# A change to a kernel

A Trainium2 kernel in Tile. Each change is traced through the code before it is run; then its result is given, and at the end why.

## The inputs

From the reference program:

~~~python
D_MODEL = 1024
BATCH = 1
SEQ = 512
DEPTH = 1
N_META = 16
CONV_WIDTH = D_MODEL
CONV_KERNEL = 31
RWKV_HEAD = 64
RWKV_HEADS = D_MODEL // RWKV_HEAD
RWKV_WIDTH = RWKV_HEADS * RWKV_HEAD
DECAY_LORA = 64
ICLR_LORA = 64
GATE_LORA = 160
D_FF = 2816
FFN_KERNEL = 3
ALPHA = (2.0 * DEPTH) ** 0.25
BETA = (8.0 * DEPTH) ** -0.25
LN_EPS = 1e-5
GN_EPS = 64e-5
N_RWKV_COLS = 3 * RWKV_WIDTH + DECAY_LORA + ICLR_LORA + GATE_LORA
N_IN = 2 * CONV_WIDTH + N_RWKV_COLS + 2 * D_MODEL
kernel_name = "hybrid_conformer_rwkv7_gated_deepnorm"
_first_inputs = setup_inputs
_narrow_inputs = setup_inputs
~~~

The reference program's inputs, by name, type and shape:

~~~text
x: float32 [1, 512, 1024]
meta_tokens: float32 [16, 1024]
ln_in_g: float32 [1024]
ln_in_b: float32 [1024]
w_in: float32 [1, 1024, 7456]
b_gate: float32 [1, 2048]
conv_dw: float32 [1, 31, 1024]
conv_dw_b: float32 [1, 1024]
conv_ln_g: float32 [1, 1024]
conv_ln_b: float32 [1, 1024]
w_conv_out: float32 [1, 1024, 1024]
rwkv_mu: float32 [1, 3360]
w0: float32 [1, 1024]
w_decay_up: float32 [1, 64, 1024]
a0: float32 [1, 1024]
a_up: float32 [1, 64, 1024]
g_up: float32 [1, 160, 1024]
k_k: float32 [1, 1024]
k_a: float32 [1, 1024]
r_k: float32 [1, 16, 64]
lnx_g: float32 [1, 1024]
lnx_b: float32 [1, 1024]
w_rwkv_out: float32 [1, 1024, 1024]
w_o: float32 [1, 1024, 1024]
ln1_g: float32 [1, 1024]
ln1_b: float32 [1, 1024]
ffn_up: float32 [1, 1024, 5632]
ffn_dw: float32 [1, 3, 5632]
ffn_down: float32 [1, 2816, 1024]
ln2_g: float32 [1, 1024]
ln2_b: float32 [1, 1024]
~~~

## The kernel

This version passes the check below.

~~~python
from contextlib import ExitStack, nullcontext
from itertools import chain as chain_
import numpy as np
import concourse.bass as bass
import concourse.tile as tile
from concourse import mybir
from concourse.masks import make_identity
from concourse._compat import with_exitstack
F32 = mybir.dt.float32
F32R = mybir.dt.float32r
AF = mybir.ActivationFunctionType
ALU = mybir.AluOpType
PSUM = bass.MemoryType.PSUM
DRAM = bass.MemoryType.DRAM
P = 128
D = 1024
NK = D // P
SEQ = 512
NMETA = 16
T = SEQ + NMETA
HD = 64
NH = 16
NCH = 9
OFF = 64 - NMETA
DFF = 2816
NF = DFF // P
KC = 31
Q0 = 14
NQ = T - Q0
HALF = ((0, 272), (272, 528))
QH = ((14, 272), (272, 528))
C_RW = 2048
C_R, C_K, C_V = C_RW, C_RW + 1024, C_RW + 2048
C_LORA = C_RW + 3072
C_GA = C_LORA + 288
C_GB = C_GA + 1024
ALPHA = 2.0 ** 0.25
LN_EPS = 1e-5
GN_EPS = 64e-5
EXPM05 = float(np.exp(-0.5))
BACK = 3000
NKEEP = 6
GW = 132
SCHEDULE = ("G0 K0 P0 T0 G1 S01 K1 P1 C0 K2 F0 G2 S12 K3 P2 C1 G3 F1 K4 S23 G4 P3 C2 F2 A S34 K5 P4 C3 F3 G5 S4 A "
            "T5 K6 P5 G6 C4 F4 S56 P6 C5 K7 F5 G7 S67 A A A P7 C6 F6 S7 A A C7 A A N A A A A A A A F7")
@with_exitstack
def hybrid_block(ctx: ExitStack, tc: tile.TileContext, a, out, dbg=None):
    nc = tc.nc
    V, S, G, TE = nc.vector, nc.scalar, nc.gpsimd, nc.tensor
    def dump(name, ap):
        if dbg is not None and name in dbg:
            nc.sync.dma_start(out=dbg[name], in_=ap)
    def pool(stack, name, side, **kw):
        return stack.enter_context(tc.tile_pool(name=name, bufs=1, side=side, reuse_waits="tile", **kw))
    front = tc.high_priority
    def back():
        return tc.high_priority(offset=-BACK)
    def behind(ins, first, why):
        tc.add_manual_dep(ins.ins, first.ins.name, mybir.DependencyInfo(mybir.DependencyClass.NoSync,
                                                                mybir.DependencyReason.DATA), reason=why)
    cp = pool(ctx, "const", "left")
    dr = ctx.enter_context(tc.tile_pool(name="scratch", bufs=1, space=DRAM))
    ctx_w, ctx_h, ctx_ps = ExitStack(), ExitStack(), ExitStack()
    wp = pool(ctx_w, "weights", "left")
    hp = pool(ctx_h, "hpool", "left")
    psp = pool(ctx_ps, "ps", "left", space=PSUM)
    def bank(tag, bufs):
        return psp.tile([P, 512], F32, name="ps_" + tag, tag=tag, bufs=bufs)
    gbank = lambda: bank("g", 3)
    xbank = lambda: bank("x", 2)
    abank = lambda: bank("a", 2)
    mbank = lambda: bank("m", 1)
    ident = cp.tile([P, P], F32, name="ident")
    make_identity(nc, ident)
    eps_ln = cp.tile([P, 1], F32, name="eps_ln")
    G.memset(eps_ln, LN_EPS)
    eps_gn = cp.tile([P, 1], F32, name="eps_gn")
    G.memset(eps_gn, GN_EPS)
    ones_d = cp.tile([P, P], F32, name="ones_d")
    G.memset(ones_d, 1.0 / D)
    bones = cp.tile([P, P], F32, name="bones")
    G.memset(bones, 0.0)
    G.memset(bones[0:64, 0:64], 1.0)
    G.memset(bones[64:128, 64:128], 1.0)
    e2 = cp.tile([P, 2], F32, name="e2")
    G.memset(e2, 0.0)
    G.memset(e2[0:64, 0:1], 1.0)
    G.memset(e2[64:128, 1:2], 1.0)
    cmask = cp.tile([P, P], F32, name="cmask")
    G.memset(cmask, 1.0)
    for r0 in (0, 64):
        G.affine_select(out=cmask[r0:r0 + 64, 0:64], in_=cmask[r0:r0 + 64, 0:64], pattern=[[1, 64]],
                        compare_op=ALU.is_gt, fill=0.0, base=0, channel_multiplier=-1)
        G.affine_select(out=cmask[r0:r0 + 64, 64:128], in_=cmask[r0:r0 + 64, 64:128], pattern=[[1, 64]],
                        compare_op=ALU.is_ge, fill=0.0, base=0, channel_multiplier=-1)
    smask = cp.tile([P, NCH, 65], F32, name="smask")
    G.memset(smask, 1.0)
    G.memset(smask[:, :, 0:1], 0.0)
    w0_init = cp.tile([32, 16], F32, name="w0_init")
    V.tensor_tensor(out=w0_init, in0=ident[0:32, 0:16], in1=ident[0:32, 16:32], op=ALU.add)
    prm = cp.tile([P, 128 + 27 + 31 * 8 + 3 * 44], F32, name="prm")
    names = ["w0", "a0", "k_k", "k_a", "r_k", "lnx_g", "lnx_b", "conv_dw_b",
             "conv_ln_g", "conv_ln_b", "ln1_g", "ln1_b"]
    col = {n: 43 + 8 * i for i, n in enumerate(names)}
    C_MU, C_BG, C_CW, C_FW = 16, 139, 155, 155 + 248
    hhi = hp.tile([P, NK, T], F32R, name="hhi")
    hlo = hp.tile([P, NK, T], F32R, name="hlo")
    def pcol(c, j=0, n=1):
        return prm[:, c + j:c + j + n]
    def par(name, j):
        return prm[:, col[name] + j:col[name] + j + 1]
    def split(dst_hi, dst_lo, src, hi_engine="s"):
        if hi_engine == "s":
            S.copy(out=dst_hi, in_=src)
        else:
            V.tensor_copy(out=dst_hi, in_=src)
        V.tensor_tensor(out=dst_lo, in0=src, in1=dst_hi.bitcast(F32), op=ALU.subtract)
    def wsplit(raw_ap, shape, wpool, after=None, bufs=2):
        wpool = wpool or wp
        with nullcontext() if after is not None else front():
            raw = wp.tile(shape, F32, name="wr", tag="wr", bufs=2)
            load = nc.sync.dma_start(out=raw, in_=raw_ap)
            if after is not None:
                behind(load, after, "weights behind the input")
            hi = wpool.tile(shape, F32R, name="wh", tag="wh", bufs=bufs)
            lo = wpool.tile(shape, F32R, name="wl", tag="wl", bufs=bufs)
            split(hi, lo, raw)
        return hi, lo
    def wload(dram, c0, wpool=None, after=None, bufs=2):
        return wsplit(dram[:, c0:c0 + P].rearrange("(k p) n -> p k n", p=P), [P, NK, P], wpool, after, bufs)
    def gemm(ps, w, xh, xl, sl, nk=NK):
        wh, wl = w
        for k in range(nk):
            TE.matmul(ps, wh[:, k, :], xh(k, sl), start=(k == 0), stop=False)
            TE.matmul(ps, wl[:, k, :], xh(k, sl), start=False, stop=False)
            TE.matmul(ps, wh[:, k, :], xl(k, sl), start=False, stop=(k == nk - 1))
    hh = lambda k, sl: hhi[:, k, sl]
    hl = lambda k, sl: hlo[:, k, sl]
    w_in = a["w_in"][0]
    drv = cp.tile([P, 8 * 7 + 27 + 248 + 16 + 120], F32, name="drv")
    D_NKK, D_HKK, D_HKA, D_FKA, D_HW0, D_HA0 = (8 * i for i in range(6))
    D_OMU, D_HCW, D_HBG, D_SCW = 56, 83, 331, 347
    def dcol(c, j=0, n=1):
        return drv[:, c + j:c + j + n]
    def derive(dst, src, n, mul, add=0.0):
        V.tensor_scalar(out=drv[:, dst:dst + n], in0=prm[:, src:src + n], scalar1=mul, scalar2=add,
                        op0=ALU.mult, op1=ALU.add)
    ctx_a1, ctx_a2 = ExitStack(), ExitStack()
    sp = pool(ctx_a2, "scan", "left")
    c_dr = dr.tile([NK, P, NQ], F32, name="c_dr")
    o_dr = dr.tile([NK, P, NQ], F32, name="o_dr")
    g_dr = dr.tile([2 * NK, P, NQ], F32, name="g_dr")
    ya_dr = dr.tile([NK, P, NQ], F32, name="ya_dr")
    def shifted_half(dst, off, w, mi, hf, rows=P):
        t0, t1 = HALF[hf]
        if hf == 0:
            G.memset(dst[:, 0:off + 1], 0.0)
        pt = gbank()
        n = t1 - t0
        gemm(pt[:, :n], w, hh, hl, slice(t0, t1))
        m = n if t1 < T else n - 1
        with front():
            S.activation(out=dst[:rows, off + t0 + 1:off + t0 + 1 + m], in_=pt[:rows, :m], func=AF.Copy,
                         scale=prm[:rows, C_MU + mi:C_MU + mi + 1])
            V.scalar_tensor_tensor(out=dst[:rows, off + t0:off + t1], in0=pt[:rows, :n],
                                   scalar=drv[:rows, D_OMU + mi:D_OMU + mi + 1],
                                   in1=dst[:rows, off + t0:off + t1], op0=ALU.mult, op1=ALU.add)
    def shifted_gemm(dst, off, w, mi, rows=P):
        for hf in range(2):
            shifted_half(dst, off, w, mi, hf, rows)
    lwp = sp.tile([P, T], F32R, name="lwp")
    lap = sp.tile([P, T], F32R, name="lap")
    lg0h = sp.tile([P, T], F32R, name="lg0h")
    lg0l = sp.tile([P, T], F32R, name="lg0l")
    lg1p = sp.tile([96, T], F32R, name="lg1p")
    ctx_l = ExitStack()
    lp = pool(ctx_l, "lora", "right")
    lx = lp.tile([P, T], F32, name="lx")
    lg0 = lp.tile([P, T], F32, name="lg0")
    lg1 = lp.tile([32, T], F32, name="lg1")
    with tc.tile_pool(name="start", bufs=1, side="right", reuse_waits="tile") as st:
        prow = [st.tile([P, P], F32, name=f"prow{i}") for i in range(6)]
        with front():
            xt = []
            for i in range(5):
                n = NMETA if i == 0 else P
                x_t = st.tile([P, D], F32, name=f"x_t{i}")
                src = a["meta_tokens"] if i == 0 else a["x"][0, (i - 1) * P:i * P, :]
                xdma = nc.sync.dma_start(out=x_t[:n], in_=src)
                xt.append((x_t, n))
            vec = lambda n: (a[n] if len(a[n].shape) == 1 else a[n][0]).rearrange("(r p) -> r p", p=P)
            mu = a["rwkv_mu"][0]
            nc.scalar.dma_start(out=prow[0][0:8, :], in_=vec("ln_in_g"))
            nc.scalar.dma_start(out=prow[0][8:16, :], in_=vec("ln_in_b"))
            nc.scalar.dma_start(out=prow[0][16:42, :], in_=mu[0:3328].rearrange("(r p) -> r p", p=P))
            nc.scalar.dma_start(out=prow[0][42:43, 0:32], in_=mu[3328:3360].rearrange("(r p) -> r p", p=32))
            nc.scalar.dma_start(out=prow[0][42:43, 32:128], in_=mu[3232:3328].rearrange("(r p) -> r p", p=96))
        for i, n in enumerate(names):
            src = a[n][0].rearrange("(r q) n -> r (q n)", q=2) if n == "r_k" else vec(n)
            G.dma_start(out=prow[1][8 * i:8 * i + 8, :], in_=src)
        G.dma_start(out=prow[1][96:112, :], in_=vec("b_gate"))
        cw = a["conv_dw"][0].rearrange("j (c p) -> (j c) p", p=P)
        G.dma_start(out=prow[2], in_=cw[0:128])
        G.dma_start(out=prow[3][0:120, :], in_=cw[128:248])
        fw = a["ffn_dw"][0].rearrange("j (c p) -> (j c) p", p=P)
        G.dma_start(out=prow[4][0:88, :], in_=fw[0:88])
        G.dma_start(out=prow[5][0:44, :], in_=fw[88:132])
        def load_params(i, c0, n):
            pt = mbank()
            TE.transpose(pt[:, 0:n], prow[i][0:n, :], ident[0:n, 0:n])
            V.tensor_copy(out=prm[:, c0:c0 + n], in_=pt[:, 0:n])
        def norm(x_t, n):
            stt = st.tile([P, 2, 6], F32, name="stt", bufs=5)
            for i in range(2):
                V.bn_stats(out=stt[:n, i, :], in_=x_t[:n, 512 * i:512 * i + 512])
            mv = st.tile([P, 2], F32, name="mv", bufs=5)
            V.bn_aggr(out=mv[:n], in_=stt[:n])
            rs = st.tile([P, 1], F32, name="rs", bufs=5)
            S.activation(out=rs[:n], in_=mv[:n, 1:2], func=AF.Sqrt, bias=eps_ln[:n])
            V.reciprocal(out=rs[:n], in_=rs[:n])
            V.tensor_scalar(out=x_t[:n], in0=x_t[:n], scalar1=mv[:n, 0:1], scalar2=rs[:n],
                            op0=ALU.subtract, op1=ALU.mult)
        def to_channels(hf):
            t0, t1 = HALF[hf]
            for c in range(NK):
                pt = gbank()
                cols = 0
                for x_t, n in xt[0:3] if hf == 0 else xt[3:5]:
                    TE.transpose(pt[:, cols:cols + n], x_t[0:n, c * P:(c + 1) * P], ident[0:n, 0:n])
                    cols += n
                hf_t = st.tile([P, 272], F32, name="hf_t", bufs=3)
                S.activation(out=hf_t[:, :cols], in_=pt[:, :cols], func=AF.Identity,
                             scale=prm[:, c:c + 1], bias=prm[:, 8 + c:9 + c])
                split(hhi[:, c, t0:t1], hlo[:, c, t0:t1], hf_t[:, :cols], "v")
        with front():
            for x_t, n in xt[0:3]:
                norm(x_t, n)
            load_params(0, 0, 43)
            to_channels(0)
        for x_t, n in xt[3:5]:
            norm(x_t, n)
        derive(D_OMU, C_MU, 27, -1.0, 1.0)
        lora = ((lx, P), (lg0, P), (lg1, 32))
        wl_ = [wload(w_in, C_LORA + P * i, after=xdma) for i in range(2)]
        for i in range(2):
            shifted_half(lora[i][0], 0, wl_[i], 24 + i, 0)
        to_channels(1)
        for i in range(2):
            shifted_half(lora[i][0], 0, wl_[i], 24 + i, 1)
        shifted_gemm(lg1, 0, wload(w_in, C_LORA + 2 * P), 26, 32)
        c0 = 43
        for i, n in ((1, 112), (2, 128), (3, 120), (4, 88), (5, 44)):
            load_params(i, c0, n)
            c0 += n
        dump("hhi", hhi.bitcast(F32))
        dump("hlo", hlo.bitcast(F32))
    derive(D_NKK, col["k_k"], 8, -1.0)
    derive(D_HKK, col["k_k"], 8, 0.5)
    derive(D_HKA, col["k_a"], 8, 0.5)
    derive(D_FKA, col["k_a"], 8, -0.5, 1.0)
    derive(D_HW0, col["w0"], 8, 0.5)
    derive(D_HA0, col["a0"], 8, 0.5)
    derive(D_HCW, C_CW, 248, 0.5)
    derive(D_HBG, C_BG, 16, 0.5)
    taps = drv[:, D_HCW:D_HCW + 240].rearrange("p (j two c) -> p j two c", two=2, c=8)
    V.tensor_tensor(out=drv[:, D_SCW:D_SCW + 120].rearrange("p (j c) -> p j c", c=8), in0=taps[:, :, 0, :],
                    in1=taps[:, :, 1, :], op=ALU.add)
    S.activation(out=lx[0:64, :], in_=lx[0:64, :], func=AF.Tanh)
    S.copy(out=lwp[0:64, :], in_=lx[0:64, :])
    V.tensor_tensor(out=lwp[64:128, :], in0=lx[0:64, :], in1=lwp[0:64, :].bitcast(F32), op=ALU.subtract)
    S.copy(out=lap[64:128, :], in_=lx[64:128, :])
    V.tensor_tensor(out=lap[0:64, :], in0=lx[64:128, :], in1=lap[64:128, :].bitcast(F32), op=ALU.subtract)
    for t_ in (lg0, lg1):
        S.activation(out=t_, in_=t_, func=AF.Tanh, scale=0.5)
        V.tensor_scalar(out=t_, in0=t_, scalar1=0.5, scalar2=0.5, op0=ALU.mult, op1=ALU.add)
    split(lg0h, lg0l, lg0)
    for r0 in (0, 32):
        S.copy(out=lg1p[r0:r0 + 32, :], in_=lg1)
    V.tensor_tensor(out=lg1p[64:96, :], in0=lg1, in1=lg1p[0:32, :].bitcast(F32), op=ALU.subtract)
    ctx_l.close()
    wul = [sp.tile([P, 2, P], F32R, name=f"wul{i}") for i in range(2)]
    for t_ in wul:
        G.memset(t_.bitcast(F32), 0.0)
    ra = pool(ctx_a1, "proj", "right")
    def rkv(p):
        k = ra.tile([P, OFF + T], F32, name="k", bufs=2)
        v = ra.tile([P, 64 + OFF + T], F32, name="v", bufs=2)
        r = ra.tile([P, OFF + T], F32, name="r", bufs=2)
        for i, (dst, c, off) in enumerate(((k, C_K, OFF), (v, C_V, OFF + 64), (r, C_R, OFF))):
            shifted_gemm(dst, off, wload(w_in, c + P * p), p + (8, 16, 0)[i])
        return r, k, v
    def prep(p, r, k, v):
        wur = ra.tile([P, 2, P], F32, name="wur", bufs=1)
        for i, n in enumerate(("w_decay_up", "a_up")):
            for r0 in (0, 64):
                nc.sync.dma_start(out=wur[r0:r0 + 64, i, :], in_=a[n][0, :, P * p:P * p + P])
        wuh = ra.tile([P, 2, P], F32R, name="wuh", bufs=1)
        wl_p = wul[p % 2]
        S.copy(out=wuh, in_=wur)
        for i, rw in enumerate((slice(0, 64), slice(64, 128))):
            G.tensor_tensor(out=wl_p[rw, i, :], in0=wur[rw, i, :], in1=wuh[rw, i, :].bitcast(F32), op=ALU.subtract)
        E = ra.tile([P, NCH, 65], F32, name="E")
        cum = ra.tile([P, NCH, 65], F32, name="cum")
        Ei = ra.tile([P, NCH, 65], F32, name="Ei")
        th = ra.tile([P, OFF + T], F32, name="th")
        G.memset(E, 0.0)
        G.memset(th[:, 0:OFF], 0.0)
        for hf, (t0, t1) in enumerate(HALF):
            n = t1 - t0
            pt = abank()
            TE.matmul(pt[:, :n], wuh[:, 0, :], lwp[:, t0:t1], start=True, stop=False)
            TE.matmul(pt[:, :n], wl_p[:, 0, :], lwp[:, t0:t1], start=False, stop=True)
            if hf == 0:
                S.activation(out=E[:, 0, 65 - NMETA:65], in_=pt[:, 0:NMETA], func=AF.Tanh, scale=0.5,
                             bias=dcol(D_HW0, p))
                S.activation(out=E[:, 1:5, 1:65], in_=pt[:, NMETA:272].rearrange("p (c t) -> p c t", t=64),
                             func=AF.Tanh, scale=0.5, bias=dcol(D_HW0, p))
            else:
                S.activation(out=E[:, 5:9, 1:65], in_=pt[:, 0:256].rearrange("p (c t) -> p c t", t=64),
                             func=AF.Tanh, scale=0.5, bias=dcol(D_HW0, p))
            pt = abank()
            TE.matmul(pt[:, :n], wuh[:, 1, :], lap[:, t0:t1], start=True, stop=False)
            TE.matmul(pt[:, :n], wl_p[:, 1, :], lap[:, t0:t1], start=False, stop=True)
            S.activation(out=th[:, OFF + t0:OFF + t1], in_=pt[:, :n], func=AF.Tanh, scale=0.5,
                         bias=dcol(D_HA0, p))
        V.tensor_scalar(out=E[:, :, 1:65], in0=E[:, :, 1:65], scalar1=-0.5 * EXPM05, scalar2=-0.5 * EXPM05,
                        op0=ALU.mult, op1=ALU.add)
        V.tensor_tensor_scan(out=cum.rearrange("p c t -> p (c t)"), data0=smask.rearrange("p c t -> p (c t)"),
                             data1=E.rearrange("p c t -> p (c t)"), initial=0.0, op0=ALU.mult, op1=ALU.add)
        S.activation(out=E, in_=cum, func=AF.Exp)
        S.activation(out=Ei, in_=cum, func=AF.Exp, scale=-1.0)
        lc = sp.tile([P, NCH], F32, name="lc", bufs=2)
        V.tensor_copy(out=lc, in_=E[:, :, 64])
        AR = sp.tile([P, NCH, P], F32, name="AR", bufs=2)
        BK = ra.tile([P, NCH, P], F32, name="BK", bufs=1)
        c3 = lambda x: x.rearrange("p (c t) -> p c t", t=64)
        r3, k3, th3 = c3(r), c3(k), c3(th)
        V.scalar_tensor_tensor(out=AR[:, :, 0:64], in0=k3, scalar=dcol(D_NKK, p), in1=E[:, :, 0:64],
                               op0=ALU.mult, op1=ALU.mult)
        V.tensor_tensor(out=AR[:, :, 64:128], in0=r3, in1=E[:, :, 1:65], op=ALU.mult)
        V.scalar_tensor_tensor(out=BK[:, :, 0:64], in0=th3, scalar=1.0, in1=k3, op0=ALU.add, op1=ALU.mult)
        V.scalar_tensor_tensor(out=BK[:, :, 0:64], in0=BK[:, :, 0:64], scalar=dcol(D_HKK, p),
                               in1=Ei[:, :, 1:65], op0=ALU.mult, op1=ALU.mult)
        sq = ra.tile([P, 640], F32, name="sq", tag="tmp", bufs=2)[:, 0:OFF + T]
        S.activation(out=sq, in_=k, func=AF.Square, scale=par("k_k", p))
        S.activation(out=th, in_=th, func=AF.Identity, scale=dcol(D_HKA, p), bias=dcol(D_FKA, p))
        V.tensor_tensor(out=BK[:, :, 64:128], in0=k3, in1=th3, op=ALU.mult)
        rk = ra.tile([P, 640], F32, name="rk", tag="tmp", bufs=2)[:, 0:OFF + T]
        V.scalar_tensor_tensor(out=c3(rk), in0=r3, scalar=par("r_k", p), in1=BK[:, :, 64:128],
                               op0=ALU.mult, op1=ALU.mult)
        V.tensor_tensor(out=BK[:, :, 64:128], in0=BK[:, :, 64:128], in1=Ei[:, :, 1:65], op=ALU.mult)
        pm = mbank()
        toks = [(0, 66)] + [(64 + P * i, 64 + P * i + P) for i in range(4)]
        for i, (t0, t1) in enumerate(toks):
            TE.matmul(pm[0:t1 - t0, 2 * i:2 * i + 2], sq[:, t0:t1], e2, start=True, stop=True)
        nsc = ra.tile([P, 5, 2], F32, name="nsc", bufs=2)
        V.tensor_scalar(out=nsc[0:66, 0, :], in0=pm[0:66, 0:2], scalar1=1e-24, scalar2=None, op0=ALU.max)
        V.tensor_scalar(out=nsc[:, 1:5, :], in0=pm[:, 2:10].rearrange("p (c h) -> p c h", h=2),
                        scalar1=1e-24, scalar2=None, op0=ALU.max)
        V.reciprocal(out=nsc[0:66, 0, :], in_=nsc[0:66, 0, :])
        V.reciprocal(out=nsc[:, 1:5, :], in_=nsc[:, 1:5, :])
        nsb = ra.tile([P, 640], F32, name="nsb", tag="tmp", bufs=2).rearrange("p (c h n) -> p c h n", h=2, n=HD)
        S.copy(out=nsb[0:66, 0], in_=nsc[0:66, 0, :].unsqueeze(2).broadcast_to([66, 2, HD]))
        S.copy(out=nsb[:, 1:5], in_=nsc[:, 1:5, :].unsqueeze(3).broadcast_to([P, 4, 2, HD]))
        for g0, g1, c0, c1 in ((0, 3, 0, 5), (3, 5, 5, NCH)):
            pt = abank()
            for i in range(g0, g1):
                t0, t1 = toks[i]
                TE.transpose(pt[:, t0 - 64 * c0:t1 - 64 * c0], nsb[0:t1 - t0, i].rearrange("p h n -> p (h n)"),
                             ident[0:t1 - t0, 0:t1 - t0])
            V.tensor_tensor(out=BK[:, c0:c1, 0:64], in0=BK[:, c0:c1, 0:64],
                            in1=pt[:, 0:64 * (c1 - c0)].rearrange("p (c t) -> p c t", t=64), op=ALU.mult)
        bv = sp.tile([P, NQ], F32, name="bv", bufs=2)
        for t0, t1 in QH:
            pt = abank()
            n = t1 - t0
            TE.matmul(pt[:, :n], bones, rk[:, OFF + t0:OFF + t1], start=True, stop=True)
            V.tensor_tensor(out=bv[:, t0 - Q0:t1 - Q0], in0=pt[:, :n], in1=v[:, 64 + OFF + t0:64 + OFF + t1],
                            op=ALU.mult)
        Gt = sp.tile([P, 2, NCH, GW], F32, name="Gt", bufs=2)
        G.memset(Gt.rearrange("p h c (two x) -> p (h c two) x", two=2)[:, :, 64:66], 0.0)
        for c0, c1 in ((0, 1), (1, 5), (5, 9)):
            pts = [abank(), abank()]
            for c in range(c0, c1):
                for h in range(2):
                    o = pts[h][:, P * (c - c0):P * (c - c0 + 1)]
                    TE.matmul(o, BK[64 * h:64 * h + 64, c, :], AR[64 * h:64 * h + 64, c, :], start=True, stop=True)
            for h in range(2):
                V.tensor_tensor(out=Gt[:, h, c0:c1, :].rearrange("p c (two x) -> p c two x", two=2)[:, :, :, 0:64],
                                in0=pts[h][:, 0:P * (c1 - c0)].rearrange("p (c two t) -> p c two t", two=2, t=64),
                                in1=cmask.rearrange("p (two t) -> p two t", two=2).unsqueeze(1).broadcast_to(
                                    [P, c1 - c0, 2, 64]), op=ALU.mult)
        G.tensor_tensor(out=AR[:, 1:NCH, :], in0=AR[:, 1:NCH, :],
                        in1=lc[:, 0:NCH - 1].unsqueeze(2).broadcast_to([P, NCH - 1, P]), op=ALU.mult)
        BT = sp.tile([P, NCH, P], F32, name="BT", bufs=2)
        UV = sp.tile([P, NCH, P], F32, name="UV", bufs=2)
        G.memset(UV[0:64], 0.0)
        for c0, c1 in ((0, 1), (1, 5), (5, 9)):
            pt = abank()
            for c in range(c0, c1):
                TE.transpose(pt[:, P * (c - c0):P * (c - c0 + 1)], BK[:, c, :], ident)
            S.copy(out=BT[:, c0:c1, :], in_=pt[:, 0:P * (c1 - c0)].rearrange("p (c x) -> p c x", x=P))
            pt = abank()
            for c in range(c0, c1):
                TE.transpose(pt[:, P * (c - c0):P * (c - c0 + 1)], v[:, 64 * c:64 * c + P], ident)
            S.copy(out=UV[64:128, c0:c1, :], in_=pt[64:128, 0:P * (c1 - c0)].rearrange("p (c x) -> p c x", x=P))
        return dict(p=p, AR=AR, G=Gt, BT=BT, UV=UV, lc=lc, bv=bv)
    a21 = sp.tile([P, 4, P], F32, name="a21")
    t22 = sp.tile([P, 4, P], F32, name="t22")
    G.memset(a21, 0.0)
    G.memset(t22, 0.0)
    def solve(pr, extra=()):
        Gt = pr["G"]
        dA = dr.tile([2, 16, 32, 32], F32, name="dA", bufs=2)
        dB = dr.tile([16, 32, 32], F32, name="dB", bufs=2)
        dA0 = dr.tile([2, 16, 16], F32, name="dA0", bufs=2)
        dT = dr.tile([2, 16, 32, 32], F32, name="dT", bufs=2)
        dT0 = dr.tile([32, 16], F32, name="dT0", bufs=2)
        blk = [slice(0, 32), slice(32, 64)]
        for h in range(2):
            hc = slice(8 * h, 8 * h + 8)
            for b in range(2):
                nc.sync.dma_start(out=dA[b, hc].rearrange("c s t -> s c t"), in_=Gt[blk[b], h, 1:9, blk[b]])
            nc.scalar.dma_start(out=dB[hc].rearrange("c s t -> s c t"), in_=Gt[blk[0], h, 1:9, blk[1]])
        G.dma_start(out=dA0.rearrange("h s t -> s h t"), in_=Gt[OFF:64, :, 0, OFF:64])
        L = sp.tile([P, 32, 32], F32, name="L")
        W = sp.tile([P, 8, 32], F32, name="W")
        L0 = sp.tile([32, 16, 16], F32, name="L0")
        W0 = sp.tile([32, 16], F32, name="W0")
        a21s = sp.tile([P, 4, 32], F32, name="a21s", tag="s22", bufs=2)
        for q in range(4):
            nc.sync.dma_start(out=L[32 * q:32 * q + 32].rearrange("p s t -> p (s t)"),
                              in_=dA.rearrange("b c s t -> (b c) (s t)"))
        nc.scalar.dma_start(out=a21s, in_=dB.rearrange("(u i) s t -> (i s) u t", i=4))
        for h in range(2):
            G.dma_start(out=L0[16 * h:16 * h + 16].rearrange("p s t -> p (s t)"),
                        in_=dA0[h].rearrange("s t -> (s t)").unsqueeze(0).broadcast_to([16, 256]))
        for i in range(4):
            S.copy(out=a21[32 * i:32 * i + 32, :, 32 * i:32 * i + 32], in_=a21s[32 * i:32 * i + 32])
        G.memset(W, 0.0)
        w_flat = W.rearrange("p j t -> p (j t)")
        for q in range(4):
            G.memset(w_flat[32 * q:32 * q + 32, q:q + 36 * 7 + 1:36], 1.0)
        G.tensor_copy(out=W0, in_=w0_init)
        tmp = sp.tile([P, 96], F32, name="stmp")
        def step(s):
            nj, m = s // 4 + 1, 31 - s
            tv = tmp[:, 0:nj * m].rearrange("p (j t) -> p j t", t=m)
            yield V.tensor_tensor(out=tv, in0=L[:, s, s + 1:32].unsqueeze(1).broadcast_to([P, nj, m]),
                                  in1=W[:, 0:nj, s:s + 1].broadcast_to([P, nj, m]), op=ALU.mult)
            yield V.tensor_tensor(out=W[:, 0:nj, s + 1:32], in0=W[:, 0:nj, s + 1:32], in1=tv, op=ALU.add)
        def small():
            for s in range(15):
                yield V.scalar_tensor_tensor(out=W0[:, s + 1:16], in0=L0[:, s, s + 1:16], scalar=W0[:, s:s + 1],
                                             in1=W0[:, s + 1:16], op0=ALU.mult, op1=ALU.add)
        between, prev = chain_(small(), extra), None
        for s in range(31):
            for ins in step(s):
                if prev is not None:
                    behind(ins, prev, "work between dependent steps")
                prev = next(between, None)
        for _ in between:
            pass
        G.dma_start(out=dT0, in_=W0)
        for q in range(4):
            (nc.sync, nc.scalar)[q % 2].dma_start(out=dT.rearrange("b c j t -> (b c) j t")[:, q::4, :],
                                                  in_=W[32 * q:32 * q + 32])
        return dT, dT0
    def merge(pr, dT, dT0):
        Gt = pr["G"]
        blk = [slice(0, 32), slice(32, 64)]
        t11 = sp.tile([P, 4, 32], F32, name="t11")
        t22s = sp.tile([P, 4, 32], F32, name="t22s", tag="s22", bufs=2)
        nc.sync.dma_start(out=t11, in_=dT[0].rearrange("(u i) j t -> (i j) u t", i=4))
        nc.scalar.dma_start(out=t22s, in_=dT[1].rearrange("(u i) j t -> (i j) u t", i=4))
        for h in range(2):
            for b in range(2):
                nc.sync.dma_start(out=Gt[blk[b], h, 1:9, blk[b]],
                                  in_=dT[b, 8 * h:8 * h + 8].rearrange("c j t -> j c t"))
        G.dma_start(out=Gt[OFF:64, :, 0, OFF:64], in_=dT0.rearrange("(h j) t -> j h t", h=2))
        t11n = sp.tile([P, 4, 32], F32, name="t11n")
        V.transpose(out=t11n.rearrange("p u t -> p (u t)"), in_=t11.rearrange("p u t -> p (u t)"))
        for i in range(4):
            S.copy(out=t22[32 * i:32 * i + 32, :, 32 * i:32 * i + 32], in_=t22s[32 * i:32 * i + 32])
        pt = mbank()
        for u in range(4):
            TE.matmul(pt[:, 32 * u:32 * u + 32], a21[:, u, :], t11n[:, u, :], start=True, stop=True)
        pp = sp.tile([P, 4, 32], F32, name="pp")
        S.copy(out=pp, in_=pt[:, 0:P].rearrange("p (u t) -> p u t", t=32))
        pt = mbank()
        for u in range(4):
            TE.matmul(pt[0:32, P * u:P * u + P], pp[:, u, :], t22[:, u, :], start=True, stop=True)
        S.copy(out=Gt[0:32, :, 1:9, 32:64], in_=pt[0:32, :].rearrange("p (h c t) -> p h c t", h=2, t=32))
    Rz = [sp.tile([P, P], F32, name=f"Rz{i}") for i in range(2)]
    Sb = [sp.tile([P, P], F32, name=f"Sb{i}") for i in range(2)]
    for t_ in Rz + Sb:
        G.memset(t_, 0.0)
    def chain(pr):
        Y = sp.tile([P, 5, P], F32, name="Y", bufs=2)
        G.memset(Y[0:64, 0, :], 0.0)
        mm = lambda o, l, r, start: TE.matmul(o, l, r, start=start, stop=True, skip_group_check=True)
        Gt, UV, lc = pr["G"], pr["UV"], pr["lc"]
        half = [slice(0, 64), slice(64, 128)]
        at = lambda i, h: slice(P * i + 64 * h, P * i + 64 * h + 64)
        def keys(X, c, start):
            for h in range(2):
                mm(X[0:66, at(0, h)], Gt[:, h, c, 0:66], UV[:, c, half[h]], start and h == 0)
        X = xbank()
        keys(X, 0, True)
        for c in range(NCH):
            y0 = 0 if c % 2 == 1 else 64
            yo = Y[y0:y0 + 64, (c + 1) // 2, :]
            if c > 0:
                mm(X[:, 0:P], pr["AR"][:, c, :], Sb[(c - 1) % 2], False)
                keys(X, c, False)
            R = Rz[c % 2]
            S.copy(out=R[0:64, :], in_=X[0:64, 0:P])
            if c > 0:
                S.copy(out=yo, in_=X[64:128, 0:P])
            for h in range(2):
                mm(X[0:66, at(1, h)], Gt[:, h, c, 0:66], R[:, half[h]], False)
            S.copy(out=UV[0:64, c, :], in_=X[0:64, P:2 * P])
            if c < NCH - 1:
                Xn = xbank()
                mm(Xn[:, 2 * P:3 * P], pr["BT"][:, c, :], UV[:, c, :], True)
                for h in range(2):
                    o, n = Sb[c % 2][half[h], half[h]], Xn[half[h], at(2, h)]
                    if c == 0:
                        S.copy(out=o, in_=n)
                    else:
                        V.scalar_tensor_tensor(out=o, in0=Sb[(c - 1) % 2][half[h], half[h]],
                                               scalar=lc[half[h], c - 1:c], in1=n, op0=ALU.mult, op1=ALU.add)
            for h in range(2):
                mm(X[0:66, at(3, h)], Gt[:, h, c, 66:132], UV[:, c, half[h]], False)
            if c > 0:
                V.tensor_tensor(out=yo, in0=yo, in1=X[0:64, 3 * P:4 * P], op=ALU.add)
            else:
                S.copy(out=yo, in_=X[0:64, 3 * P:4 * P])
            X = Xn
        return Y
    def finish(pr, Y):
        p = pr["p"]
        ng = 5 * 2
        yv = Y.rearrange("p s (h n) -> p (s h) n", n=HD)
        bs = sp.tile([P, ng, 2, 3], F32, name="gbs", bufs=2)
        for i in range(ng):
            V.bn_stats(out=bs[:, i].rearrange("p a b -> p (a b)"), in_=yv[:, i, :])
        mv = sp.tile([P, 4, ng], F32, name="gmv", bufs=2)
        V.tensor_tensor(out=mv[:, 0], in0=bs[:, :, 0, 1], in1=bs[:, :, 1, 1], op=ALU.subtract)
        V.tensor_tensor(out=mv[:, 1], in0=bs[:, :, 0, 2], in1=bs[:, :, 1, 2], op=ALU.add)
        V.scalar_tensor_tensor(out=mv[:, 0], in0=mv[:, 0], scalar=HD / 4.0, in1=mv[:, 0], op0=ALU.mult, op1=ALU.mult)
        V.tensor_tensor(out=mv[:, 2], in0=bs[:, :, 0, 1], in1=bs[:, :, 1, 1], op=ALU.add)
        V.tensor_tensor(out=mv[:, 1], in0=mv[:, 1], in1=mv[:, 0], op=ALU.add)
        S.activation(out=mv[:, 1], in_=mv[:, 1], func=AF.Sqrt, scale=1.0 / HD, bias=eps_gn)
        V.reciprocal(out=mv[:, 1], in_=mv[:, 1])
        V.scalar_tensor_tensor(out=mv[:, 3], in0=mv[:, 2], scalar=-0.5, in1=mv[:, 1], op0=ALU.mult, op1=ALU.mult)
        for i in range(ng):
            S.activation(out=yv[:, i, :], in_=yv[:, i, :], func=AF.Identity, scale=mv[:, 1, i:i + 1],
                         bias=mv[:, 3, i:i + 1])
        pt = xbank()
        for s in range(1, 5):
            TE.transpose(pt[:, P * (s - 1):P * s], Y[:, s, :], ident)
        pm = xbank()
        TE.transpose(pm[:, 0:32], Y[96:128, 0, :], ident[96:128, 96:128])
        gur = sp.tile([P, 2, P], F32, name="gur", bufs=1)
        nc.sync.dma_start(out=gur[:, 0, :], in_=a["g_up"][0, 0:128, P * p:P * p + P])
        for r0 in (0, 32, 64):
            nc.sync.dma_start(out=gur[r0:r0 + 32, 1, :], in_=a["g_up"][0, 128:160, P * p:P * p + P])
        guh = sp.tile([P, 2, P], F32R, name="guh", bufs=1)
        gul = sp.tile([P, P], F32R, name="gul", bufs=1)
        S.copy(out=guh[:, 0, :], in_=gur[:, 0, :])
        S.copy(out=guh[0:96, 1, :], in_=gur[0:96, 1, :])
        G.tensor_tensor(out=gul, in0=gur[:, 0, :], in1=guh[:, 0, :].bitcast(F32), op=ALU.subtract)
        G.tensor_tensor(out=guh[32:64, 1, :], in0=gur[32:64, 1, :], in1=guh[32:64, 1, :].bitcast(F32),
                        op=ALU.subtract)
        on = sp.tile([P, NQ], F32, name="on", bufs=2)
        S.activation(out=on[:, 0:2], in_=pm[:, 30:32], func=AF.Identity, scale=par("lnx_g", p), bias=par("lnx_b", p))
        S.activation(out=on[:, 2:NQ], in_=pt, func=AF.Identity, scale=par("lnx_g", p), bias=par("lnx_b", p))
        V.tensor_tensor(out=on, in0=on, in1=pr["bv"], op=ALU.add)
        for t0, t1 in QH:
            pg = xbank()
            n = t1 - t0
            TE.matmul(pg[:, :n], guh[:, 0, :], lg0h[:, t0:t1], start=True, stop=False)
            TE.matmul(pg[:, :n], gul, lg0h[:, t0:t1], start=False, stop=False)
            TE.matmul(pg[:, :n], guh[:, 0, :], lg0l[:, t0:t1], start=False, stop=False)
            TE.matmul(pg[:, :n], guh[0:96, 1, :], lg1p[:, t0:t1], start=False, stop=True)
            V.tensor_tensor(out=on[:, t0 - Q0:t1 - Q0], in0=pg[:, :n], in1=on[:, t0 - Q0:t1 - Q0], op=ALU.mult)
        nc.sync.dma_start(out=o_dr[p], in_=on)
    pair = lambda x: x.rearrange("p (m two) -> p two m", two=2)
    def glu(j):
        w2 = wload(w_in, 1024 + P * j)
        w1 = wload(w_in, P * j)
        cpad = ra.tile([P, 2, (KC - 1 + T) // 2], F32, name="cpad", bufs=3)
        G.memset(cpad[:, :, 0:KC // 2], 0.0)
        col2 = lambda t: (KC - 1 + t) // 2
        for t0, t1 in HALF:
            n = t1 - t0
            pt = gbank()
            gemm(pt[:, :n], w2, hh, hl, slice(t0, t1))
            with front():
                S.activation(out=cpad[:, :, col2(t0):col2(t1)], in_=pair(pt[:, :n]), func=AF.Tanh, scale=0.5)
        for t0, t1 in HALF:
            n = t1 - t0
            pt = gbank()
            gemm(pt[:, :n], w1, hh, hl, slice(t0, t1))
            with front():
                c_ = cpad[:, :, col2(t0):col2(t1)]
                V.scalar_tensor_tensor(out=c_, in0=c_, scalar=1.0, in1=pair(pt[:, :n]), op0=ALU.add, op1=ALU.mult)
        return cpad
    def conv(j, cpad):
        m0, NM, HT = Q0 // 2, NQ // 2, KC // 2
        n0, n1 = NM + HT, NM + HT - 1
        d0 = ra.tile([P, n0], F32, name="cd0", bufs=1)
        d1 = ra.tile([P, n1], F32, name="cd1", bufs=1)
        x0, x1 = cpad[:, 0, m0:], cpad[:, 1, m0:]
        cs_ = ra.tile([P, NM], F32, name="csh", bufs=1)
        ev = ra.tile([P, 2, NM], F32, name="cev", bufs=1)
        acc = ra.tile([P, NQ], F32, name="cacc", bufs=1)
        S.activation(out=cs_, in_=x1[:, 0:NM], func=AF.Identity, scale=dcol(D_SCW, j), bias=par("conv_dw_b", j))
        yield V.tensor_tensor(out=d0, in0=x0[:, 0:n0], in1=x1[:, 0:n0], op=ALU.subtract)
        yield V.tensor_tensor(out=d1, in0=x0[:, 1:n1 + 1], in1=x1[:, 0:n1], op=ALU.subtract)
        for i in range(1, HT + 1):
            yield V.scalar_tensor_tensor(out=cs_, in0=x1[:, i:i + NM],
                                         scalar=dcol(D_SCW, 8 * i + j) if i < HT else dcol(D_HCW, 8 * 2 * i + j),
                                         in1=cs_, op0=ALU.mult, op1=ALU.add)
        yp = pair(acc)
        for i in range(HT + 1):
            for b, d in ((0, d0), (1, d1)):
                if 2 * i + b < KC:
                    lasttap = 2 * i + b + 2 >= KC
                    yield V.scalar_tensor_tensor(out=yp[:, b, :] if lasttap else ev[:, b, :], in0=d[:, i:i + NM],
                                                 scalar=dcol(D_HCW, 8 * (2 * i + b) + j),
                                                 in1=cs_ if i == 0 else ev[:, b, :], op0=ALU.mult, op1=ALU.add)
        nc.sync.dma_start(out=c_dr[j], in_=acc)
    def gate(j):
        w = wload(w_in, C_GA + P * j)
        gt = sp.tile([P, NQ], F32, name="gt", bufs=2)
        for t0, t1 in QH:
            pt = gbank()
            n = t1 - t0
            gemm(pt[:, :n], w, hh, hl, slice(t0, t1))
            with front():
                S.activation(out=gt[:, t0 - Q0:t1 - Q0], in_=pt[:, :n], func=AF.Tanh, scale=0.5,
                             bias=dcol(D_HBG, j))
        nc.sync.dma_start(out=g_dr[j], in_=gt)
    qsl = [(slice(t0 - Q0, t1 - Q0), t1 - t0) for t0, t1 in QH]
    ctx_b1 = ExitStack()
    def conv_norm():
        rb = pool(ctx_b1, "conv", "right")
        zt = lambda dt, name: rb.tile([P, NQ], dt, name=name, tag="z", bufs=17)
        cs = []
        csum = rb.tile([P, NQ], F32, name="csum")
        for j in range(NK):
            c_t = zt(F32, "c_t")
            nc.sync.dma_start(out=c_t, in_=c_dr[j])
            cs.append(c_t)
            if j == 1:
                V.tensor_tensor(out=csum, in0=cs[0], in1=cs[1], op=ALU.add)
            elif j > 1:
                V.tensor_tensor(out=csum, in0=csum, in1=c_t, op=ALU.add)
        qsum = rb.tile([P, NQ], F32, name="qsum")
        rstd = rb.tile([P, NQ], F32, name="rstd")
        for sl, n in qsl:
            pm = abank()
            TE.matmul(pm[:, :n], ones_d, csum[:, sl], start=True, stop=True)
            for j in range(NK):
                V.tensor_tensor(out=cs[j][:, sl], in0=cs[j][:, sl], in1=pm[:, :n], op=ALU.subtract)
        for j in range(NK):
            sq = qsum if j == 0 else zt(F32, "csq")
            S.activation(out=sq, in_=cs[j], func=AF.Square)
            if j > 0:
                V.tensor_tensor(out=qsum, in0=qsum, in1=sq, op=ALU.add)
        for sl, n in qsl:
            pm = abank()
            TE.matmul(pm[:, :n], ones_d, qsum[:, sl], start=True, stop=True)
            S.activation(out=rstd[:, sl], in_=pm[:, :n], func=AF.Sqrt, bias=eps_ln)
            V.reciprocal(out=rstd[:, sl], in_=rstd[:, sl])
        zh, zl = [], []
        for j in range(NK):
            V.tensor_tensor(out=cs[j], in0=cs[j], in1=rstd, op=ALU.mult)
            S.activation(out=cs[j], in_=cs[j], func=AF.Silu, scale=par("conv_ln_g", j), bias=par("conv_ln_b", j))
            zh.append(zt(F32R, "zh"))
            zl.append(zt(F32R, "zl"))
            split(zh[j], zl[j], cs[j])
        return rb, zh, zl
    raw, prs, solved, ys, cpads = {}, {}, {}, {}, {}
    gates = list(range(16))
    for step in SCHEDULE.split():
        what, p, q = step[0], int(step[1:2] or 0), int(step[2:] or -1)
        if what == "K":
            raw[p] = rkv(p)
        elif what == "P":
            prs[p] = prep(p, *raw.pop(p))
        elif what == "S":
            solved[p] = solve(prs[p], conv(q, cpads.pop(q)) if q >= 0 else ())
        elif what == "C":
            with front():
                merge(prs[p], *solved[p])
                ys[p] = chain(prs[p])
        elif what == "F":
            finish(prs[p], ys.pop(p))
        elif what == "G":
            cpads[p] = glu(p)
        elif what == "T":
            with back():
                for _ in conv(p, cpads.pop(p)):
                    pass
        elif what == "A":
            gate(gates.pop(0))
        elif what == "N":
            ctx_a1.close()
            rb, zh, zl = conv_norm()
    for j in range(NK):
        ga = rb.tile([P, NQ], F32, name="ga", bufs=2)
        nc.sync.dma_start(out=ga, in_=g_dr[j])
        w = wload(a["w_conv_out"][0], P * j)
        for sl, n in qsl:
            pt = gbank()
            gemm(pt[:, :n], w, lambda k, s: zh[k][:, s], lambda k, s: zl[k][:, s], sl)
            with front():
                V.scalar_tensor_tensor(out=ga[:, sl], in0=ga[:, sl], scalar=1.0, in1=pt[:, :n],
                                       op0=ALU.add, op1=ALU.mult)
        nc.sync.dma_start(out=ya_dr[j], in_=ga)
    ctx_b1.close()
    ctx_a2.close()
    ctx_b2, ctx_o = ExitStack(), ExitStack()
    op = pool(ctx_o, "rout", "left")
    mp = pool(ctx_b2, "mix", "right")
    ot = lambda dt, name: op.tile([P, NQ], dt, name=name, tag="ot", bufs=16)
    yt = lambda dt, name: mp.tile([P, NQ], dt, name=name, tag="yt", bufs=16)
    oh, ol, yh, yl = [], [], [], []
    for j in range(NK):
        o_t = op.tile([P, NQ], F32, name="o_t", bufs=2)
        nc.sync.dma_start(out=o_t, in_=o_dr[j])
        oh.append(ot(F32R, "oh"))
        ol.append(ot(F32R, "ol"))
        split(oh[j], ol[j], o_t)
    for j in range(NK):
        gb_ = op.tile([P, NQ], F32, name="gb_", bufs=2)
        nc.sync.dma_start(out=gb_, in_=g_dr[8 + j])
        ya = op.tile([P, NQ], F32, name="ya", bufs=2)
        nc.sync.dma_start(out=ya, in_=ya_dr[j])
        w = wload(a["w_rwkv_out"][0], P * j)
        yh.append(yt(F32R, "yh"))
        yl.append(yt(F32R, "yl"))
        for sl, n in qsl:
            pt = gbank()
            gemm(pt[:, :n], w, lambda k, s: oh[k][:, s], lambda k, s: ol[k][:, s], sl)
            with front():
                V.scalar_tensor_tensor(out=gb_[:, sl], in0=gb_[:, sl], scalar=1.0, in1=pt[:, :n],
                                       op0=ALU.add, op1=ALU.mult)
            V.tensor_tensor(out=ya[:, sl], in0=ya[:, sl], in1=gb_[:, sl], op=ALU.add)
            S.activation(out=yh[j][:, sl], in_=ya[:, sl], func=AF.Copy, scale=0.5)
            V.scalar_tensor_tensor(out=yl[j][:, sl], in0=ya[:, sl], scalar=0.5, in1=yh[j][:, sl].bitcast(F32),
                                   op0=ALU.mult, op1=ALU.subtract)
    ctx_o.close()
    h1h, h1l = hhi[:, :, Q0:T], hlo[:, :, Q0:T]
    ctx_f = ExitStack()
    fw = pool(ctx_f, "upw", "left")
    kept = [wload(a["w_o"][0], P * j, mp, bufs=NKEEP) for j in range(NKEEP)]
    half_tile = lambda name, n, bufs: mp.tile([P, 258], F32, name=name, bufs=bufs)[:, :n]
    for (t0, t1), (sl, n) in zip(QH, qsl):
        pm, pv = abank(), abank()
        xs = []
        s1, s2 = half_tile("s1", n, 1), half_tile("s2", n, 1)
        for j in range(NK):
            w = kept[j] if j < NKEEP else wload(a["w_o"][0], P * j)
            pt = gbank()
            gemm(pt[:, :n], w, lambda k, s: yh[k][:, s], lambda k, s: yl[k][:, s], sl)
            x1 = half_tile("x1", n, 10)
            with front():
                V.scalar_tensor_tensor(out=x1, in0=hlo[:, j, t0:t1].bitcast(F32), scalar=ALPHA,
                                       in1=pt[:, :n], op0=ALU.mult, op1=ALU.add)
                V.scalar_tensor_tensor(out=x1, in0=hhi[:, j, t0:t1].bitcast(F32), scalar=ALPHA,
                                       in1=x1, op0=ALU.mult, op1=ALU.add)
            xs.append(x1)
            if j > 0:
                V.tensor_tensor(out=s1, in0=xs[0] if j == 1 else s1, in1=x1, op=ALU.add)
        TE.matmul(pm[:, :n], ones_d, s1, start=True, stop=True)
        with front():
            for j in range(NK):
                V.tensor_tensor(out=xs[j], in0=xs[j], in1=pm[:, :n], op=ALU.subtract)
                sq = s2 if j == 0 else half_tile("xsq", n, 2)
                S.activation(out=sq, in_=xs[j], func=AF.Square)
                if j > 0:
                    V.tensor_tensor(out=s2, in0=s2, in1=sq, op=ALU.add)
            TE.matmul(pv[:, :n], ones_d, s2, start=True, stop=True)
            rs1 = mp.tile([P, 258], F32, name="rs1")[:, :n]
            S.activation(out=rs1, in_=pv[:, :n], func=AF.Sqrt, bias=eps_ln)
            V.reciprocal(out=rs1, in_=rs1)
            for j in range(NK):
                V.tensor_tensor(out=xs[j], in0=xs[j], in1=rs1, op=ALU.mult)
                S.activation(out=xs[j], in_=xs[j], func=AF.Identity, scale=par("ln1_g", j), bias=par("ln1_b", j))
                split(h1h[:, j, sl], h1l[:, j, sl], xs[j], "s")
    dump("h1", h1h.bitcast(F32))
    fl = ExitStack()
    ctx_b2.close()
    fp = pool(fl, "ffn", "right")
    hidh = fp.tile([P, NF, SEQ], F32R, name="hidh")
    hidl = fp.tile([P, NF, SEQ], F32R, name="hidl")
    res = fp.tile([P, 4, D], F32, name="res")
    ctx_u = ExitStack()
    up = pool(ctx_u, "up", "right")
    def up_block(js):
        us = {}
        ws = [(j, i) for j in js for i in range(2)]
        wt = {x: wload(a["ffn_up"][0], DFF * x[1] + P * x[0], fw if x[1] else wp) for x in ws}
        pu = {x: up.tile([P, NQ], F32, name="pu", bufs=4) for x in ws}
        for sl, n in qsl:
            for x in ws:
                pt = gbank()
                gemm(pt[:, :n], wt[x], lambda k, s: h1h[:, k, s], lambda k, s: h1l[:, k, s], sl)
                with front():
                    S.copy(out=pu[x][:, sl], in_=pt[:, :n])
        for j, i in ws:
            m = NF * i + j
            u = up.tile([P, SEQ], F32, name="u", bufs=3)
            p_ = pu[(j, i)]
            V.tensor_scalar(out=u, in0=p_[:, 0:SEQ], scalar1=pcol(C_FW, m), scalar2=None, op0=ALU.mult)
            for t in (1, 2):
                V.scalar_tensor_tensor(out=u, in0=p_[:, t:t + SEQ], scalar=pcol(C_FW, 44 * t + m), in1=u,
                                       op0=ALU.mult, op1=ALU.add)
            us[i] = u
            if i == 1:
                S.activation(out=us[1], in_=us[1], func=AF.Silu)
                V.tensor_tensor(out=us[0], in0=us[0], in1=us[1], op=ALU.mult)
                split(hidh[:, j, :], hidl[:, j, :], us[0])
    up_block([0, 1])
    for j in range(2, NF):
        c = j - 2
        if c < NK:
            h1 = up.tile([P, SEQ], F32, name="h1", bufs=2)
            V.tensor_tensor(out=h1, in0=h1h[:, c, 2:NQ].bitcast(F32), in1=h1l[:, c, 2:NQ].bitcast(F32), op=ALU.add)
        up_block([j])
        if c < NK:
            pt = abank()
            for t in range(4):
                TE.transpose(pt[:, P * t:P * t + P], h1[:, P * t:P * t + P], ident)
            V.tensor_copy(out=res[:, :, P * c:P * c + P], in_=pt.rearrange("p (t x) -> p t x", x=P))
    ctx_u.close()
    ctx_ps.close()
    dn = pool(fl, "down", "right")
    psf = pool(fl, "psf", "left", space=PSUM)
    g2 = dn.tile([P, D], F32, name="g2")
    b2 = dn.tile([P, D], F32, name="b2")
    nc.scalar.dma_start(out=g2, in_=a["ln2_g"][0].partition_broadcast(P))
    nc.scalar.dma_start(out=b2, in_=a["ln2_b"][0].partition_broadcast(P))
    acc = [[psf.tile([P, 512], F32, name="psf", tag="f", bufs=8) for _ in range(2)] for _ in range(4)]
    wd = [wsplit(a["ffn_down"][0, P * k:P * k + P, :], [P, D], fw if k % 2 else wp) for k in range(NF)]
    def down(k, t, d):
        ts = slice(P * t, P * t + P)
        ds = slice(512 * d, 512 * d + 512)
        TE.matmul(acc[t][d], hidh[:, k, ts], wd[k][0][:, ds], start=(k == 0), stop=False)
        TE.matmul(acc[t][d], hidl[:, k, ts], wd[k][0][:, ds], start=False, stop=False)
        TE.matmul(acc[t][d], hidh[:, k, ts], wd[k][1][:, ds], start=False, stop=(k == NF - 1))
    for k in range(NF - 4):
        for t in range(4):
            for d in range(2):
                down(k, t, d)
    for t in range(4):
        x2 = dn.tile([P, D], F32, name="x2", bufs=2)
        st2 = dn.tile([P, 2, 6], F32, name="st2", bufs=2)
        for d in range(2):
            for k in range(NF - 4, NF):
                down(k, t, d)
            ds = slice(512 * d, 512 * d + 512)
            V.scalar_tensor_tensor(out=x2[:, ds], in0=res[:, t, ds], scalar=ALPHA, in1=acc[t][d],
                                   op0=ALU.mult, op1=ALU.add)
            V.bn_stats(out=st2[:, d, :], in_=x2[:, ds])
        mv2 = dn.tile([P, 2], F32, name="mv2", bufs=2)
        V.bn_aggr(out=mv2, in_=st2)
        rs2 = dn.tile([P, 1], F32, name="rs2", bufs=2)
        S.activation(out=rs2, in_=mv2[:, 1:2], func=AF.Sqrt, bias=eps_ln)
        V.reciprocal(out=rs2, in_=rs2)
        for d in range(2):
            ds = slice(512 * d, 512 * d + 512)
            V.scalar_tensor_tensor(out=x2[:, ds], in0=x2[:, ds], scalar=mv2[:, 0:1], in1=g2[:, ds],
                                   op0=ALU.subtract, op1=ALU.mult)
            V.scalar_tensor_tensor(out=x2[:, ds], in0=x2[:, ds], scalar=rs2, in1=b2[:, ds],
                                   op0=ALU.mult, op1=ALU.add)
            nc.sync.dma_start(out=out[0, P * t:P * t + P, ds], in_=x2[:, ds])
    fl.close()
    ctx_f.close()
    ctx_h.close()
    ctx_w.close()
_INS = ["x", "meta_tokens", "ln_in_g", "ln_in_b", "w_in", "b_gate", "conv_dw", "conv_dw_b", "conv_ln_g",
        "conv_ln_b", "w_conv_out", "rwkv_mu", "w0", "w_decay_up", "a0", "a_up", "g_up", "k_k", "k_a", "r_k",
        "lnx_g", "lnx_b", "w_rwkv_out", "w_o", "ln1_g", "ln1_b", "ffn_up", "ffn_dw", "ffn_down", "ln2_g", "ln2_b"]
def kernel(**inputs):
    import concourse.bacc as bacc
    from concourse.bass_utils import run_bass_kernel_spmd
    nc = bacc.Bacc("TRN2", target_bir_lowering=False, num_devices=1)
    arrays, aps = {}, {}
    for name in _INS:
        v = np.ascontiguousarray(inputs[name])
        arrays[f"in_{name}_dram"] = v
        aps[name] = nc.dram_tensor(f"in_{name}_dram", v.shape, mybir.dt.from_np(v.dtype), kind="ExternalInput").ap()
    out = nc.dram_tensor("out_0_dram", (1, SEQ, D), F32, kind="ExternalOutput").ap()
    with tile.TileContext(nc) as tc:
        hybrid_block(tc, aps, out)
    r = run_bass_kernel_spmd(nc, [arrays], core_ids=[0])
    return r.results[0]["out_0_dram"]
~~~

## The check

Each version is built for the chip and then run in the instruction-level simulator with its race detector on. The run must end, and the outputs must be finite and agree with the reference within bounds. A version can fail by a data race, a semaphore race, a deadlock, NaN or inf, wrong values, a read of memory that it has not written, or a refusal by the build. The simulator fills memory that was never written with NaN and refuses most reads of bytes that still belong to an earlier tile. Tile gives a tile its slot at its first write; tiles of one tag take their slots in the order in which the code first writes them, while other ready work may be reordered; a deadlock over slots is found when the kernel is built.

## Change 1, to the kernel above

~~~diff
--- before.py
+++ after.py
@@ -115,19 +115,25 @@
         else:
             V.tensor_copy(out=dst_hi, in_=src)
         V.tensor_tensor(out=dst_lo, in0=src, in1=dst_hi.bitcast(F32), op=ALU.subtract)
-    def wsplit(raw_ap, shape, wpool, after=None, bufs=2):
+    def wsplit(raw_ap, shape, wpool, after=None, bufs=2, add=False):
         wpool = wpool or wp
         with nullcontext() if after is not None else front():
             raw = wp.tile(shape, F32, name="wr", tag="wr", bufs=2)
             load = nc.sync.dma_start(out=raw, in_=raw_ap)
+            hi = wpool.tile(shape, F32R, name="wh", tag="wh", bufs=bufs)
+            lo = wpool.tile(shape, F32R, name="wl", tag="wl", bufs=bufs)
             if after is not None:
                 behind(load, after, "weights behind the input")
-            hi = wpool.tile(shape, F32R, name="wh", tag="wh", bufs=bufs)
-            lo = wpool.tile(shape, F32R, name="wl", tag="wl", bufs=bufs)
-            split(hi, lo, raw)
+            S.copy(out=hi, in_=raw)
+            if add:
+                S.mul(out=lo, in_=raw, mul=-1.0)
+                for q in range(0, 8, 8 // 8):
+                    G.dma_start(out=lo[:, q:q + 8 // 8, :], in_=raw_ap[:, q:q + 8 // 8, :], accum_op=ALU.add)
+            else:
+                V.tensor_tensor(out=lo, in0=raw, in1=hi.bitcast(F32), op=ALU.subtract)
         return hi, lo
-    def wload(dram, c0, wpool=None, after=None, bufs=2):
-        return wsplit(dram[:, c0:c0 + P].rearrange("(k p) n -> p k n", p=P), [P, NK, P], wpool, after, bufs)
+    def wload(dram, c0, wpool=None, after=None, bufs=2, add=False):
+        return wsplit(dram[:, c0:c0 + P].rearrange("(k p) n -> p k n", p=P), [P, NK, P], wpool, after, bufs, add)
     def gemm(ps, w, xh, xl, sl, nk=NK):
         wh, wl = w
         for k in range(nk):
@@ -633,7 +639,7 @@
                                                  in1=cs_ if i == 0 else ev[:, b, :], op0=ALU.mult, op1=ALU.add)
         nc.sync.dma_start(out=c_dr[j], in_=acc)
     def gate(j):
-        w = wload(w_in, C_GA + P * j)
+        w = wload(w_in, C_GA + P * j, add=True)
         gt = sp.tile([P, NQ], F32, name="gt", bufs=2)
         for t0, t1 in QH:
             pt = gbank()
@@ -804,7 +810,7 @@
     def up_block(js):
         us = {}
         ws = [(j, i) for j in js for i in range(2)]
-        wt = {x: wload(a["ffn_up"][0], DFF * x[1] + P * x[0], fw if x[1] else wp) for x in ws}
+        wt = {x: wload(a["ffn_up"][0], DFF * x[1] + P * x[0], fw if x[1] else wp, bufs=2 - x[1]) for x in ws}
         pu = {x: up.tile([P, NQ], F32, name="pu", bufs=4) for x in ws}
         for sl, n in qsl:
             for x in ws:
@@ -846,7 +852,7 @@
     nc.scalar.dma_start(out=g2, in_=a["ln2_g"][0].partition_broadcast(P))
     nc.scalar.dma_start(out=b2, in_=a["ln2_b"][0].partition_broadcast(P))
     acc = [[psf.tile([P, 512], F32, name="psf", tag="f", bufs=8) for _ in range(2)] for _ in range(4)]
-    wd = [wsplit(a["ffn_down"][0, P * k:P * k + P, :], [P, D], fw if k % 2 else wp) for k in range(NF)]
+    wd = [wsplit(a["ffn_down"][0, P * k:P * k + P, :], [P, D], fw if k % 2 else wp, bufs=2 - k % 2) for k in range(NF)]
     def down(k, t, d):
         ts = slice(P * t, P * t + P)
         ds = slice(512 * d, 512 * d + 512)
~~~

### Trace

1. The diff, hunk by hunk.
   - `wsplit` gains `add`. The `wh` and `wl` tile() calls move above `behind(...)`. `split` is replaced by `S.copy(out=hi, in_=raw)` plus either the old `V.tensor_tensor` or `S.mul` and eight accumulating DMAs into `lo`.
   - `wload` passes `add` on.
   - `gate` asks for `add=True` (tags `wr`, `wh`, `wl` of `wp`, shape [128, 8, 128]).
   - `up_block` passes `bufs=2 - x[1]`: 2 in `wp` for i = 0, 1 in `fw` for i = 1.
   - The `wd` list passes `bufs=2 - k % 2`: 2 in `wp`, 1 in `fw`.

2. Moved tile() calls. Could they change which slot is taken or when? A slot comes with the first write, which is still `S.copy` for `hi`. The `lo` write still follows it in the code, so the moved tile() calls by themselves take nothing sooner. `behind(load, after, ...)` still acts on the same `load`. With `add=False` the two instructions equal `split` with its default `hi_engine="s"`. This is closed.

3. The `add` arithmetic. `S.mul(out=lo, in_=raw, mul=-1.0)` writes all 128 × 1024 elements of `lo` as -raw, rounded by the same F32R output as `S.copy` uses for `hi`. That gives -hi. The DMAs then add the exact DRAM weights, leaving raw - hi, the value that the subtraction gave. For q = 0 the slice is `lo[:, 0:1, :]`, for q = 4 it is `lo[:, 4:5, :]`, and for q = 7 it is `lo[:, 7:8, :]`. Step and width are both 8 // 8 = 1, so the eight slices cover all 8 k blocks once. Every byte has been written by `S.mul` before any accumulate reads it.

4. Can accumulates lose additions? The Trainium skill's page on DMA warns that an accumulate reads its destination and writes it later with nothing holding the bytes. Here each DMA names its own 512-byte run per partition, and no two overlap. The earlier writer is `S.mul` and the later reader is the `wl` matmul of `gemm`; both share the tile with the DMA, so the tracked RAW and WAW dependencies put semaphore waits between them. No two accesses to the same bytes are left unordered.

5. Is the DMA legal? Accumulation needs a DMA issued from GpSimd, and `G.dma_start` is one. The source is F32 in DRAM and the destination is F32R in SBUF, which counts as a cast, also allowed from GpSimd only. Partition is dim 0 on the SBUF side and the last dim is 128 contiguous elements. Whether accumulate and cast may be combined on an F32R destination the Trainium skill does not say; the printed lines show no refusal. This remains a small open risk at build.

6. Do the gates wait in a cycle? `gate(j)` loads one `wh` and one `wl` from `wp` with two slots each. The `lo` write of gate j needs the release of the tile two loads earlier, whose readers are matmuls of an earlier `gemm` and need nothing of gate j. `w_in` has no writer, so the DRAM reads add no dependency. This is closed.

7. Does `bufs=1` in `fw` hold where only one such tile is in use? For j = 2, `ws = [(2, 0), (2, 1)]`. `wp` gets `wh` for (2, 0) and `fw` gets `wh` for (2, 1). Its predecessor in `fw` belongs to j = 1, whose last readers are matmuls of the previous `up_block`. They do not depend on j = 2. The same holds up to j = 21, so these trips close with less overlap only.

8. The `wd` list. Odd k use the single `fw` slot. `wd[1]` is read by `down(1, t, d)`, and `wd[3]` may be written after the last of those, before `down(3, ...)`. In the k = 0..17 loop each k is used up before k + 1, so that part runs. The tail has k = 18..21 inside a t loop: t = 0, d = 0 reads `wd[18]`, `wd[19]`, `wd[20]`, `wd[21]`, then t = 0, d = 1 reads all four again, and so on to t = 3. `wd[19]` and `wd[21]` both live in `fw`. With one slot, `wd[21]` can be written only after the last `down(19, t, d)`, which is t = 3, d = 1.

9. Does the tail necessarily close a cycle? The eight `acc` tiles take separate slots, all written already at k = 0, so the tag rule on PSUM does not order these matmuls. `down(19, ...)` for t = 3 needs no result of `down(21, ...)` for t = 0 by data. A cycle exists if the TensorE order of the code is kept. If the scheduler hoists ready k = 19 matmuls for all t, this place escapes, because the `acc` banks are distinct. It is a strong suspicion rather than a certain fault.

10. The first call, `up_block([0, 1])`. `ws = [(0, 0), (0, 1), (1, 0), (1, 1)]`. All four weights are loaded by `wt` before any gemm. `wp` holds (0, 0) and (1, 0) in two slots. `fw` must hold (0, 1) and (1, 1), and now has one slot for `wh` and one for `wl`. The first writer of the (1, 1) `wh` is its `S.copy`, which waits for the release of the (0, 1) `wh`.

11. When is the (0, 1) weight released? Its readers come from `for sl, n in qsl: for x in ws:`. The gbank tiles are written in this order:
    - g1: sl0 (0, 0)
    - g2: sl0 (0, 1)
    - g3: sl0 (1, 0)
    - g4: sl0 (1, 1)
    - g5: sl1 (0, 0)
    - g6: sl1 (0, 1)

    g6 is the last reader of (0, 1), and g4 is the first reader of (1, 1).

12. Can reordering save it, as it may in step 9? g1 to g6 are different tiles of the one tag `g` with `bufs=3`, and tiles of one tag are first written in code order. So g6 cannot be first written before g4. g4 needs the (1, 1) `wh`, whose slot needs the (0, 1) release, which needs g6's matmuls. The cycle is g4 → weight (1, 1) → release of (0, 1) → g6 → g4. `front()` alters priority only and does not break it. In the version before the change the two `fw` slots held both weights at once.

13. Weighing. The cycle of step 12 is present on every schedule that obeys the tag order, and it is found when the kernel is built, before any data moves. The tail of step 8 may add a second one. The accumulating DMA is sound in values and order; only its F32R destination leaves some chance of an operand refusal earlier in the build. The forecast is that the build stops on a deadlock over the `fw` slots in `up_block([0, 1])`.

Verdict before the run: it deadlocks (chance of passing: 3 in 100).

### Result

The version deadlocked.

~~~text
DeadlockException: Deadlock detected!
Tile wh_10375 (needed by I-10377, InstTensorCopy from kernel.py::127) is waiting for a slot of tag 'wh' (without tag= or offset=, a tile's tag is its name) of pool 'upw' (bufs=1); all of that tag's slots are held by wh_10363.
Tile wr_10623 (needed by I-10624, InstDMACopy from kernel.py::122) is waiting for a slot of tag 'wr' (without tag= or offset=, a tile's tag is its name) of pool 'weights' (bufs=2); all of that tag's slots are held by wr_10373, wr_10617.
Tile wh_10619 (needed by I-10621, InstTensorCopy from kernel.py::127) is waiting for a slot of tag 'wh' (without tag= or offset=, a tile's tag is its name) of pool 'weights' (bufs=2); all of that tag's slots are held by wh_10357, wh_10369.
If the tiles on a line above must be live at the same time, raise bufs= for their tag or give some of them another tag.
  line 905, in kernel: with tile.TileContext(nc) as tc:
~~~

## Trying a fix

Steps 10 to 12 found it: `wh_10375` is the (1, 1) weight in `upw` (bufs=1), and `wh_10363` is (0, 1). Splitting `up_block([0, 1])` keeps one slot. Step 8's overlap of `wd[19]` and `wd[21]` is mended by a two-k tail.

~~~diff
--- before.py
+++ after.py
@@ -832,5 +832,6 @@
                 V.tensor_tensor(out=us[0], in0=us[0], in1=us[1], op=ALU.mult)
                 split(hidh[:, j, :], hidl[:, j, :], us[0])
-    up_block([0, 1])
+    up_block([0])
+    up_block([1])
     for j in range(2, NF):
         c = j - 2
@@ -860,5 +861,5 @@
         TE.matmul(acc[t][d], hidl[:, k, ts], wd[k][0][:, ds], start=False, stop=False)
         TE.matmul(acc[t][d], hidh[:, k, ts], wd[k][1][:, ds], start=False, stop=(k == NF - 1))
-    for k in range(NF - 4):
+    for k in range(NF - 2):
         for t in range(4):
             for d in range(2):
@@ -868,5 +869,5 @@
         st2 = dn.tile([P, 2, 6], F32, name="st2", bufs=2)
         for d in range(2):
-            for k in range(NF - 4, NF):
+            for k in range(NF - 2, NF):
                 down(k, t, d)
             ds = slice(512 * d, 512 * d + 512)
~~~

Each `up_block` now needs one `fw` weight, whose predecessor's matmuls belong to an earlier call. The tail holds only `wd[20]` in `wp` and `wd[21]` in `fw`; every k from 0 to 21 still enters each `acc` once and in order. No tile grows. The main risk left is the accumulating DMA into F32R `lo`, hidden so far by the deadlock; the expected result is a pass. Chance of passing: 86 in 100.

The patched version passed the check.

The patched version passed, so one slot per `fw` tag and the accumulating DMAs hold in the check; it was not run on a chip. The patch cures the fault and keeps the whole change, giving up the interleaving of blocks 0 and 1 and part of the tail's grouping by `t`. "Each" overreaches: `up_block([0])` has no predecessor in `fw`. No run tested the tail edits alone, so their need is unproven. Restoring `bufs=2` in `up_block` would take back that part of the change.

## Why change 1 failed

The check's slot rule decides the case: a tile takes its slot at its first write, and tiles of one tag are first written in code order. The shared PSUM tag `g` therefore keeps the gemms of `up_block` in the order of its loops. Before the change, two slots each for `wh` and `wl` in `fw` let both i = 1 weights live together, so that order needed no early release.

On a chip. The build stops while the instructions are being ordered, so no program exists and nothing reaches a chip.

The trace in hindsight. The forecast was right, and steps 10 to 12 decided it. The pass also settles the operand doubt of step 5 for the check: the patched version still runs the accumulating DMAs into the F32R `lo`. The suspicion of steps 8 and 9, `wd[19]` and `wd[21]` sharing one slot, was not run separately and stays open; step 9 was right to call it uncertain, since `acc` has eight slots. The patched version avoids it by leaving only k = 20 and k = 21 in the tail, one in each pool.

To carry over. When a change lowers `bufs` for a weight tag, count how many tiles of that tag the largest call keeps live, here `up_block([0, 1])` rather than `up_block([j])`. Then check whether the last reader of a tile must come, by data or by the order of a shared tag (here the PSUM tag `g`), after the first reader of the tile that takes its slot.
